# A change to a kernel

A Trainium2 kernel in raw Bass. Each change is traced through the code before it is run; then its result is given, and at the end why.

## The inputs

From the reference program:

~~~python
D_MODEL = 1024
BATCH = 1
SEQ = 256
DEPTH = 2
GRID_W = 64
CTX_LEN = 256
N_MIXERS = 3
Q_BLOCK = 128
ROPE_THETA = 10000.0
NORM_EPS = 1e-6
N_MOD = 6
MLA_HEADS = 8
MLA_Q_LORA = 512
MLA_KV_LORA = 256
MLA_NOPE = 128
MLA_ROPE = 64
MLA_V = 128
CONV_WIDTH = 3
CONV_DIM = D_MODEL
GQA_HEADS = 16
GQA_KV_HEADS = 8
GQA_HEAD_DIM = 128
MOE_GROUPS = 4
MOE_EXPERTS_PER_GROUP = 8
MOE_EXPERTS = MOE_GROUPS * MOE_EXPERTS_PER_GROUP
MOE_TOP_K = 2
MOE_FF = 512
MOE_BLOCK = 128
N_A_LAYERS = DEPTH // 2
N_B_LAYERS = DEPTH - N_A_LAYERS
RMS_EPS = 1e-6
GATED_NORM_EPS = 1e-5
SSM_EXPAND = 2
SSM_D_INNER = SSM_EXPAND * D_MODEL
SSM_HEAD_DIM = 64
SSM_N_HEADS = SSM_D_INNER // SSM_HEAD_DIM
SSM_N_GROUPS = 8
SSM_D_STATE = 128
SSM_CONV = 4
SSM_CHUNK = 128
SSM_CONV_DIM = SSM_D_INNER + 2 * SSM_N_GROUPS * SSM_D_STATE
SSM_IN_DIM = SSM_D_INNER + SSM_CONV_DIM + SSM_N_HEADS
ATT_PATTERNS = ((128, 1), (512, 4), (2048, 16))
ATT_N_GROUPS = len(ATT_PATTERNS)
ATT_HEAD_DIM = 128
def setup_inputs(seed=0):
    out = dict(first_inputs(seed))
    for name, value in second_inputs(seed + 1).items():
        if name != "x":
            out[name + "_2"] = value
    return out
def setup_inputs(seed=0):
    import zlib
    import numpy as np
    out = dict(_drawn_inputs(seed))
    spreads = {}
    factors = {'mla_g_q': 8.0,
     'mla_g_kv': 5.9,
     'a_norm_2': 3.796,
     'ssm_conv_b_2': 4.102,
     'ssm_d_2': 53.328,
     'ssm_norm_2': 5.718,
     'kv_norm_2': 8.0,
     'b_norm_2': 8.0,
     'ffn_norm_2': 5.367}
    for name, (base, spread) in spreads.items():
        noise = np.random.default_rng([zlib.crc32(name.encode()), seed]).standard_normal(out[name].shape)
        drawn = base * np.exp(spread * noise) if base else spread * noise
        out[name] = __import__('jax').numpy.asarray(drawn.astype(out[name].dtype))
    for name, factor in factors.items():
        out[name] = (out[name] * factor).astype(out[name].dtype)
    return out
~~~

## The kernel

This version passes the check below. Parts that the changes do not touch are left out, as marked.

~~~python
# ... lines 1 to 3 stand in the diff
from concourse import mybir
from concourse.alu_op_type import AluOpType as ALU
F32 = mybir.dt.float32
F32R = mybir.dt.float32r
I32 = mybir.dt.int32
U32 = mybir.dt.uint32
ACT = mybir.ActivationFunctionType
AX = mybir.AxisListType
P = 128
# ... lines 13 to 18 stand in the diff
CTX = 256
N_MOD = 6
# ... lines 21 to 23 left out
MLA_ROPE = 64
# ... lines 25 to 29 left out
GROUPS = 4
PER_GROUP = 8
EXPERTS = GROUPS * PER_GROUP
FF = 512
KF = FF // P
# ... lines 35 to 49 left out
ROPE_DIM = ATT_D // 4
# ... lines 51 to 57 left out
def column_layout():
    parts = [("cond", (KD, 2)), ("b_mod", (2, N_MOD * KD)), ("norm_mix", (2, KD)), ("norm_ffn", (2, KD)),
# ... lines 60 to 63 left out
    at, out = 0, {}
    for name, shape in parts:
# ... lines 66 to 68 left out
def row_layout():
    parts = [("route_bias_0", GROUPS + EXPERTS), ("route_bias_1", GROUPS + EXPERTS), ("first_4", GROUPS),
             ("first_8", PER_GROUP), ("count", P), ("dt_bias", HEADS), ("a_log", HEADS), ("d_skip", HEADS)]
    at, out = 0, {}
# ... lines 73 to 79 left out
class Signal:
    def __init__(self, sem, step=1):
        self.sem, self.step, self.n, self.values, self.known = sem, step, 0, {}, False
    def up(self, *key):
        self.n += self.step
        if key:
            self.mark(*key)
        return self.sem, self.step
    def mark(self, *key):
        assert self.known or key not in self.values, key
        assert not self.known or self.values[key] == self.n, key
        self.values[key] = self.n
    def at(self, *key):
        return self.sem, self.values[key] if self.known else 1
    def now(self):
        return self.sem, self.n
    def restart(self):
        self.n, self.known = 0, True
class Gate:
    def __init__(self, engine):
        self.engine, self.passed = engine, {}
    def wait_ge(self, sem, value):
        if value > self.passed.get(sem, 0):
            self.passed[sem] = value
            self.engine.wait_ge(sem, value)
# ... lines 105 to 113 left out
class Arena:
    def __init__(self, tensor, size, rounded):
        self.tensor, self.size, self.at, self.rounded = tensor, size, 0, rounded
    def take_twins(self, *shape):
        at = self.at
        plain = self.take(*shape)
        self.at = at
        return plain, self.take(*shape, tensor=self.rounded)
    def take_rounded(self, *shape):
        return self.take(*shape, tensor=self.rounded)
    def take(self, *shape, tensor=None):
        n = int(np.prod(shape))
        view = shaped((tensor or self.tensor)[:, self.at:self.at + n], shape)
        self.at += n
        assert self.at <= self.size, (self.at, self.size)
        return view
def shaped(view, shape):
    if len(shape) > 1:
        names = " ".join("abc"[:len(shape)])
        view = view.rearrange(f"p ({names}) -> p {names}", **dict(zip("abc", shape[:-1])))
    return view
def along(ap, n):
    return ap.unsqueeze(len(ap.shape)).broadcast_to([*ap.shape, n])
def across(ap, n, dim=1):
    shape = list(ap.shape)
    return ap.unsqueeze(dim).broadcast_to([*shape[:dim], n, *shape[dim:]])
class Banks:
    def __init__(self, psum, first):
        self.psum, self.first, self.table = psum, first, {}
        self.restart()
    def restart(self):
        self.turn, self.held, self.emptied = 0, set(), [self.first] * len(self.psum)
    def next(self, signal, *key):
        while self.turn in self.held:
            self.turn = (self.turn + 1) % len(self.psum)
        b, self.turn = self.turn, (self.turn + 1) % len(self.psum)
        (before, name), self.emptied[b], self.table[key] = self.emptied[b], (signal, key), b
        return self.psum[b], before.at(*name)
# ... lines 152 to 154 left out
        self.held.discard(self.table[key])
    def of(self, *key):
# ... lines 157 to 169 stand in the diff
        self.size = max(first + int(np.prod(shape)) for shape, first, *_ in pieces)
# ... lines 171 to 179 stand in the diff
        ring.landed[slot].mark(self.name)
    def landed(self):
        return self.ring.landed[self.number % RING].at(self.name)
    def cut(self, tensors, n=0):
        return [shaped(tensors[(self.number + n) % RING][:, first:first + int(np.prod(shape))], shape)
                for shape, first, *_ in self.pieces]
    def raw(self):
        return self.cut(self.ring.slots)
    def high(self):
        return self.cut(self.ring.rounded, 1)
    def low(self):
        return self.cut(self.ring.rounded)
# ... lines 192 to 198 stand in the diff
        ring, slot, n = self.ring, self.number % RING, self.size
        w.wait_ge(*self.k.act.at("high", self.name))
        e.tensor_tensor(ring.rounded[slot][:, 0:n].bitcast(F32R), ring.slots[slot][:, 0:n],
                        ring.rounded[(self.number + 1) % RING][:, 0:n], ALU.subtract
# ... lines 203 to 208 stand in the diff
        source = k.a["w_mod"][layer].rearrange("(k p) n -> p k n", p=P)
        self.chunks = {at: Chunk(k, ("w_mod", layer, at), ((KD, 512), 0, source[:, :, at * 512:(at + 1) * 512]), split=False)
                       for at in range(first, self.end)}
    def fetch(self, e, w, at):
        self.chunks[at].fetch(e, w)
    def open_tensor(self, e, w):
        k, key = self.k, ("mod", self.layer, self.first)
        _, emptied = k.banks.next(k.dve, *key)
        k.banks.hold(*key)
        w.wait_ge(*emptied)
    def step_tensor(self, e, w, at, turn=True):
        k, chunk = self.k, self.chunks[at]
        bank, emptied = k.banks.next(k.act, "mod row", self.layer, at)
        w.wait_ge(*emptied)
        w.wait_ge(*chunk.landed())
        (weights,) = chunk.raw()
        end = k.product(e, bank[0:2, :], lambda i: k.silu_cond[:, i, :], lambda i: weights[:, i, :], KD)
# ... lines 226 to 229 left out
    def turn_tensor(self, e, w, at):
        k, bank = self.k, self.k.banks.of("mod", self.layer, self.first)
# ... lines 232 to 235 left out
        end.then_inc(*k.pe.up("mod turn", self.layer, at))
# ... lines 237 to 239 left out
    def step_scalar(self, e, w, at):
        k = self.k
        w.wait_ge(*k.pe.at("mod row", self.layer, at))
        if at - 2 >= self.first:
            w.wait_ge(*k.pe.at("mod turn", self.layer, at - 2))
        bank = k.banks.of("mod row", self.layer, at)
        e.activation(self.row(at)[0:2, :], bank[0:2, :], ACT.Copy).then_inc(*k.act.up("mod row", self.layer, at))
    def close_vector(self, e, w):
        k, dve = self.k, self.k.dve
        tiles = slice(4 * self.first, 4 * self.end)
        bank = k.banks.of("mod", self.layer, self.first)
        out = bank[:, 2 * tiles.start:2 * tiles.stop].rearrange("p (m c) -> p m c", c=2)
        mod = k.mod[:, self.layer, :, :]
        w.wait_ge(*k.pe.at("mod turn", self.layer, self.end - 1))
        e.tensor_tensor(mod[:, tiles, :], out, along(k.col("b_mod")[:, self.layer, tiles], 2), ALU.add
                        ).then_inc(*dve.up("mod", self.layer, self.first))
        for which, (j, norm) in enumerate(((1, "norm_mix"), (4, "norm_ffn"))):
# ... lines 257 to 261 left out
class Squares:
    def __init__(self, k, name, T, buffers, per=1):
        self.k, self.name, self.T, self.buffers, self.per = k, name, T, buffers, per
# ... lines 265 to 270 left out
    def open_tensor(self, e, w):
        k = self.k
        _, emptied = k.banks.next(k.dve, "mean", self.name)
# ... lines 274 to 294 left out
class Kernel:
    def __init__(self, nc, ctx, a):
        self.nc, self.ctx, self.a = nc, ctx, a
        self.signals = []
        self.pe, self.act, self.dve, self.pool = (
            self.counted(n) for n in ("matmul_done", "scalar_done", "vector_done", "gpsimd_done"))
        self.constants = self.counted("constants_landed", 16)
        self.psum = [ctx.enter_context(nc.psum_tensor(f"bank_{i}", [P, BANK], F32)) for i in range(8)]
        self.banks = Banks(self.psum, (self.constants, ("constants",)))
        self.ring = Ring(self)
        self.layout, ncol = column_layout()
        self.row_at, nrow = row_layout()
        self.cols, self.rows = self.sb("cols", [P, ncol]), self.sb("rows", [P, nrow])
        self.mats = self.sb("mats", [P, len(MATS), P])
        self.X = self.sb("residual", [P, KD, SEQ + CTX])
        self.A, self.A_rounded = self.twins("normed", [P, KD, SEQ + CTX])
        self.rstd = self.sb("rstd", [P, SEQ + CTX])
        self.mod = self.sb("mod", [P, 2, N_MOD * KD, 2])
        self.gain = self.sb("gain", [P, 2, 2, KD, 2])
        self.silu_cond = self.sb("silu_cond", [P, KD, 2])
        self.arena_size = 17600
        self.arena_tensor, self.arena_rounded = self.twins("arena", [P, self.arena_size])
    def counted(self, name, step=1):
        self.signals.append(Signal(self.ctx.enter_context(self.nc.semaphore(name)), step))
        return self.signals[-1]
    def sb(self, name, shape, dt=F32):
        return self.ctx.enter_context(self.nc.sbuf_tensor(name, shape, dt))
    def twins(self, name, shape):
        at = -(-self.nc.sbuf_base // 32) * 32
# ... lines 324 to 328 left out
        at, shape = self.layout[name]
        return shaped(self.cols[:, at:at + int(np.prod(shape))], shape)
    def row(self, name):
        at, n = self.row_at[name]
# ... lines 333 to 349 left out
    def turn(self, e, out, in_, rows=P):
        return e.transpose(out, in_, self.mats[0:rows, 0, 0:rows])
    def product3(self, e, w, out, weights, values, n_k, ready, tiles=None, weights_move=False, start=True, stop=True):
# ... lines 353 to 363 left out
    def linear3_tensor(self, e, w, chunk, tag, first, n, values, n_k, T, empties, tiles=None, after=None):
        pe, (high,), (low,) = self.pe, chunk.high(), chunk.low()
# ... lines 366 to 378 left out
        bank, emptied = self.banks.next(self.dve, "mean", name)
# ... lines 380 to 402 left out
            e.tensor_tensor(low(k).bitcast(F32R), value(k), high(k), ALU.subtract).then_inc(*self.dve.up(tag, "low", k))
# ... lines 404 to 415 left out
        halves = [(c, slice(c * SEQ, (c + 1) * SEQ)) for c in range(T // SEQ)]
# ... lines 417 to 451 left out
    def __init__(self, k):
        self.k = k
# ... lines 454 to 471 left out
def k_flat(view):
    return view.rearrange("p a b -> p (a b)")
# ... lines 474 to 477 left out
        ar = k.arena()
        self.CQ = ar.take(4, T)
        ar.at = 0
        self.S = [ar.take(BANK) for _ in range(4)]
# ... lines 482 to 489 left out
        self.raw = self.KN[:, 0, :]
# ... lines 491 to 495 left out
        self.first = Modulation(k, 0, 0, 4, lambda at: early[at % 2])
# ... lines 497 to 519 left out
        self.turned = k.rstd[:, 0:SEQ]
    def probs(self, h):
        banks, T = self.k.banks, self.T
# ... lines 523 to 526 left out
        for at in range(3):
# ... lines 528 to 533 left out
        for chunk in self.w_uq:
# ... lines 535 to 537 left out
        for at in range(7, 12):
            self.rest.fetch(e, w, at)
        for chunk in self.w_o:
# ... lines 541 to 543 left out
        pe, act, dve, banks = k.pe, k.act, k.dve, k.banks
        self.first.open_tensor(e, w)
        k.mean_tensor(e, w, "mla in", k.A, KD, T, D)
        for at in range(4):
# ... lines 548 to 551 left out
        high, low = self.w_dkv.high(), self.w_dkv.low()
# ... lines 553 to 573 left out
        for c, chunk in enumerate(self.w_uq):
# ... lines 575 to 652 left out
        parts = (lambda i: self.O_high[:, i, :]), (lambda i: self.O_low[:, i, :])
# ... lines 654 to 657 left out
        for n, chunk in enumerate(self.w_o):
# ... lines 659 to 663 left out
        pe, act, dve, banks = k.pe, k.act, k.dve, k.banks
        for at, n, view in ((0, SEQ, self.cos), (SEQ, SEQ, self.sin), (2 * SEQ, P, self.rot)):
# ... lines 666 to 670 left out
        for at in range(3):
# ... lines 672 to 739 left out
        pe, act, dve, pool, banks = k.pe, k.act, k.dve, k.pool, k.banks
# ... lines 741 to 754 left out
        for buf, n_k, name, gain in ((self.CQ, 4, "cq", "g_q"), (self.CKV, 2, "ckv", "g_kv")):
# ... lines 756 to 771 left out
            e.tensor_tensor(src[:, 0:SEQ], src[:, 0:SEQ], self.turned[:, :], ALU.add).then_inc(*dve.up("turned", name))
        rotate("k", self.raw, act.at("ckv", 2))
        half = MLA_ROPE
# ... lines 775 to 825 left out
class Moe:
    def __init__(self, k, layer, T, cap, before):
        self.k, self.layer, self.T, self.cap, self.before, a = k, layer, T, cap, before, k.a
# ... lines 829 to 831 left out
        self.y_rows = k.nc.dram_tensor(f"y_rows_{layer}", [n_blocks * EXPERTS * cap, D], F32, kind="Internal").ap()
        self.router = k.counted(f"router_landed_{layer}", 16)
        self.rows_out = [k.counted(f"rows_stored_{layer}_{j}", 16) for j in range(2)]
        self.y_out = [k.counted(f"y_stored_{layer}_{j}", 16) for j in range(2)]
# ... lines 836 to 840 left out
        ar = k.arena()
# ... lines 842 to 858 left out
        self.ep, self.e_bias, self.e_sc, self.eq8 = (ar.take(NT, PER_GROUP) for _ in range(4))
        self.hot = [ar.take(NT, PER_GROUP) for _ in range(2)]
        self.both = ar.take(NT, EXPERTS)
        self.ranks, self.loads, self.most = ar.take(NT, EXPERTS), ar.take(EXPERTS), ar.take(1)
# ... lines 863 to 895 stand in the diff
        pe, act, dve, pool, banks = k.pe, k.act, k.dve, k.pool, k.banks
# ... lines 897 to 905 left out
        bank, emptied = banks.next(dve, key, "logits")
# ... lines 907 to 914 left out
        for t in range(NT):
            for half in range(2):
# ... lines 917 to 920 left out
                end.then_inc(*pe.up(key, "row", t, half))
        fill(2, 5)
        bank, emptied = banks.next(dve, key, "ranks")
# ... lines 924 to 935 left out
        bank, emptied = banks.next(dve, key, "index")
        w.wait_ge(*emptied)
        w.wait_ge(*dve.at(key, "slots"))
        self.index_tensor(e, bank).then_inc(*pe.up(key, "index"))
# ... lines 940 to 982 stand in the diff
        def sum_after(t):
            if t >= 0:
                self.squares.tokens_tensor(e, w, t, slice(t * P, (t + 1) * P), t == SEQ // P - 1)
        for t in range(NT):
            for half in range(2):
# ... lines 988 to 992 left out
                end.then_inc(*pe.up(key, "out", t, half))
# ... lines 994 to 1007 left out
    def turned_tensor(self, e, bank, j, lo, hi):
        cap = self.cap
        for i in range(lo, hi):
            end = self.k.turn(e, bank[:, (i - lo) * cap:(i - lo + 1) * cap],
                              self.xe[0:cap, j, :].rearrange("c (p k) -> c k p", k=KD)[:, i, :], cap)
        return end
    def gate_tensor(self, e, bank, weights, j):
        cap = self.cap
        for n in range(KF):
            end = self.k.product(e, bank[:, n * cap:(n + 1) * cap],
                                 lambda i: weights[:, i, :].rearrange("p (f n) -> p n f", n=KF)[:, n, :],
                                 lambda i: self.xt[:, j, i * cap:(i + 1) * cap], KD)
        return end
    def down_tensor(self, e, bank, n, h, v, start=True, stop=False):
        for i in range(KF):
            end = e.matmul(bank[0:self.cap, :], self.h_tile(h, i).bitcast(F32R),
                           v[:, i, n * 512:(n + 1) * 512].bitcast(F32R), start=start and i == 0, stop=stop and i == KF - 1)
        return end
    def scalar(self, e, w):
        k, layer, T, NT, cap, key = self.k, self.layer, self.T, self.NT, self.cap, self.key
        pe, act, dve, pool, banks = k.pe, k.act, k.dve, k.pool, k.banks
# ... lines 1029 to 1047 left out
        for t in range(NT):
            if t >= 2:
                w.wait_ge(*self.rows_out[t % 2].at(t - 2))
            for half in range(2):
                w.wait_ge(*pe.at(key, "row", t, half))
                e.activation(self.rows[:, t % 2, half * 512:(half + 1) * 512], banks.of(key, "row", t, half)[:, :], ACT.Copy
                             ).then_inc(*act.up(key, "row", t, half))
# ... lines 1055 to 1057 left out
            w.wait_ge(*dve.at(key, "shifted", name))
            e.activation(x, x, ACT.Exp).then_inc(*act.up(key, "exp", name))
# ... lines 1060 to 1087 stand in the diff
        for t in range(SEQ // P):
# ... lines 1089 to 1098 stand in the diff
        k.meet(w, self.before)
        for i in range(KD):
            for c in range(T // SEQ):
                cols = slice(c * SEQ, (c + 1) * SEQ)
# ... lines 1103 to 1163 left out
        bank = banks.of(key, "ranks")
# ... lines 1165 to 1196 left out
        dve.mark(key, "slots")
        w.wait_ge(*pool.at(key, "index zero"))
        w.wait_ge(*pe.at(key, "index"))
# ... lines 1200 to 1229 stand in the diff
        for t, pair in enumerate(self.ga):
            w.wait_ge(*self.back[t].at("both"))
# ... lines 1232 to 1235 left out
            for half in range(2):
                bank, c = banks.of(key, "out", t, half), t * P // SEQ
                w.wait_ge(*pe.at(key, "out", t, half))
# ... lines 1239 to 1243 left out
                dve.mark(key, "out", t, half)
        k.mean_vector(e, w, ("moe", layer), SEQ, NORM_EPS)
        k.root_vector(e, w, ("moe", layer), SEQ)
        dve.mark("end", key)
    def slot_vector(self, e, j, t, n):
# ... lines 1249 to 1257 stand in the diff
    def gpsimd(self, e, w):
        k, layer, T, NT, cap, key = self.k, self.layer, self.T, self.NT, self.cap, self.key
        pe, act, dve, pool, banks = k.pe, k.act, k.dve, k.pool, k.banks
        k.meet(w, self.before)
        e.memset(self.index, 0).then_inc(*pool.up(key, "index zero"))
        w.wait_ge(*dve.at(key, "index"))
        for t in (NT - 2, NT - 1):
# ... lines 1265 to 1277 stand in the diff
            offset = bass.IndirectOffsetOnAxis(ap=self.dest[j][:, t:t + 1].bitcast(U32), axis=0)
            return e.indirect_dma_start(out=self.ga[t][j], out_offset=None, in_=source, in_offset=offset)
        for t in range(NT):
            for j in range(2):
                step = self.back[t].up()
                with e.If(over > 0):
                    fetch_rows(self.y_rows, t, j).then_inc(*step)
                with e.Else():
                    fetch_rows(self.y_rows[0:EXPERTS * cap, :], t, j).then_inc(*step)
            self.back[t].mark("both")
# ... lines 1288 to 1294 stand in the diff
        e.wait_ge(*self.y_out[1].at(last))
        e.wait_ge(*self.gathered[0].at(last - 1))
        e.wait_ge(*self.gathered[1].at(last))
# ... lines 1298 to 1303 left out
    def more_count(self, name, it, off):
        n, turns = self.n_blocks - 1, len(self.turns)
# ... lines 1306 to 1308 left out
    def more_end(self, e, it):
        turns = len(self.turns)
        e.wait_ge(*self.more_count("matmul", it, turns + 4))
        e.wait_ge(*self.more_count("scalar", it, 4))
        e.wait_ge(*self.more_count("vector", it, turns + 4))
# ... lines 1314 to 1318 left out
    def more_views(self):
        ring = self.k.ring
        shape = lambda v, n_k: v[:, :].rearrange("p (k n) -> p k n", k=n_k)
        views = [shape(ring.slots[0], KD), shape(ring.slots[1], KD), shape(ring.slots[2], KF)]
        return views, shape(ring.rounded[2], KF)
    def more_sync(self, e, w):
# ... lines 1325 to 1327 left out
        views, _ = self.more_views()
        with e.If(self.more_flag(e) > 0):
            self.more_begin(e)
            self.more_ready(e)
            with e.Fori(0, self.n_blocks - 1, 1) as n:
                with e.Fori(0, EXPERTS, 1) as x:
                    e.wait_ge(*self.more_count("matmul", n * EXPERTS + x, 0))
                    for view, source in zip(views, (self.gate, self.up, self.down)):
                        e.dma_start(view, source[bass.ds(x, 1)].rearrange("x p k n -> p (x k) n")
                                    ).then_inc(self.more["landed"].sem, 16)
            e.wait_ge(*self.more_count("matmul", (self.n_blocks - 1) * EXPERTS, 0))
    def more_tensor(self, e):
        if isinstance(e, Count):
            return
        more, psum, turns = self.more, self.k.psum, len(self.turns)
        views, low = self.more_views()
# ... lines 1344 to 1367 left out
    def more_scalar(self, e):
        if isinstance(e, Count):
            return
        more, psum, cap, turns = self.more, self.k.psum, self.cap, len(self.turns)
        views, _ = self.more_views()
# ... lines 1373 to 1396 left out
        more, psum, cap, turns = self.more, self.k.psum, self.cap, len(self.turns)
        views, low = self.more_views()
# ... lines 1399 to 1433 left out
        more, cap = self.more, self.cap
# ... lines 1435 to 1449 left out
    def __init__(self, k, before):
        self.k, self.before, a = k, before, k.a
        ar = k.arena()
        self.C, self.V = ar.take(KD, SEQ), ar.take(2, SEQ + 2)
        (self.Z, self.Z_low), self.Z_high = ar.take_twins(KD, SEQ), ar.take_rounded(KD, SEQ)
        order = [part * D + half for half in (0, 512) for part in (1, 2, 0)]
        self.w_in = [k.weights(("conv in", n), a["conv_w_in"][0], KD, n, 512) for n in order]
        self.w_out = [k.weights(("conv out", n), a["conv_w_out"][0], KD, n * 512, 512) for n in range(2)]
        self.x_parts = k.parts_of_A()
        self.squares = Squares(k, "conv out", SEQ, [k.rstd[:, 0:SEQ], k.rstd[:, SEQ:]])
        self.tiles = [((first // P) // KD, (first // P) % KD) for first in order]
# ... lines 1461 to 1465 left out
        for chunk in self.w_in + self.w_out:
# ... lines 1467 to 1469 left out
        act, dve, banks = k.act, k.dve, k.banks
        k.meet(w, self.before)
        for chunk, (part, first) in zip(self.w_in, self.tiles):
# ... lines 1473 to 1475 left out
        parts = (lambda i: self.Z_high[:, i, :]), (lambda i: self.Z_low[:, i, :])
# ... lines 1477 to 1480 left out
        for n, chunk in enumerate(self.w_out):
# ... lines 1482 to 1486 left out
        pe, act, dve, banks, taps = k.pe, k.act, k.dve, k.banks, k.col("conv_w")
# ... lines 1488 to 1493 left out
        for n, (part, first) in enumerate(self.tiles):
# ... lines 1495 to 1514 left out
        pe, act, dve, pool, banks, taps = k.pe, k.act, k.dve, k.pool, k.banks, k.col("conv_w")
# ... lines 1516 to 1523 left out
        for n, (part, first) in enumerate(self.tiles):
# ... lines 1525 to 1557 left out
    def __init__(self, k, before):
        self.k, self.before = k, before
        ar = k.arena()
        self.squares = Squares(k, "between", SEQ, [ar.take(SEQ), ar.take(SEQ)])
# ... lines 1562 to 1590 left out
        self.k, self.before, a = k, before, k.a
        self.NC = NC = SEQ // CHUNK
        self.mask_landed = k.counted("ssm_mask_landed", 16)
        ar = k.arena()
# ... lines 1595 to 1625 left out
        for chunk in self.w_z + self.w_xbc + [self.w_dt] + self.w_out:
# ... lines 1627 to 1629 left out
        pe, act, dve, pool, banks = k.pe, k.act, k.dve, k.pool, k.banks
        k.meet(w, self.before)
        for n, chunk in enumerate(self.w_z):
# ... lines 1633 to 1960 left out
    def __init__(self, k, layer, before):
        self.k, self.layer, self.before, self.key, a = k, layer, before, ("ffn", layer), k.a
        ar = k.arena()
        self.pad = FFN_CONV - 1
        (self.H, self.H_low), self.H_high = ar.take_twins(KFF, SEQ), ar.take_rounded(KFF, SEQ)
        self.PB, self.acc = ar.take(4, 2, SEQ + self.pad), ar.take(4, 2, SEQ)
        w_up = a["ffn_w_up_2"][layer].rearrange("(k p) (j n) -> p k j n", p=P, j=2)
        self.w_up = [Chunk(k, ("ffn up", layer, n), ((KD, 256), 0, w_up[:, :, 0, n * 256:(n + 1) * 256]),
                           ((KD, 256), KD * 256, w_up[:, :, 1, n * 256:(n + 1) * 256])) for n in range(KFF // 2)]
        w_down = a["ffn_w_down_2"][layer].rearrange("(k p) n -> p k n", p=P)
        self.down = [(0, KFF % 4)] + [(f, 4) for f in range(KFF % 4, KFF, 4)]
        self.w_down = [Chunk(k, ("ffn down", layer, n), ((n_k, D), 0, w_down[:, first:first + n_k, :]))
                       for n, (first, n_k) in enumerate(self.down)]
        self.x_parts = k.parts_of_A()
        self.squares = Squares(k, ("ffn out", layer), SEQ, [k.rstd[:, 0:SEQ], k.rstd[:, SEQ:]])
# ... lines 1976 to 2372 left out
class Finish:
    def __init__(self, k, before):
        self.k, self.before = k, before
        self.stored = k.counted("result_stored", 16)
# ... lines 2377 to 2380 left out
    def scalar(self, e, w):
        k = self.k
        w.wait_ge(*k.dve.at("final 2"))
        e.dma_start(k.a["y"].rearrange("(k p) t -> p k t", p=P), k.A[:, :, 0:SEQ]).then_inc(*self.stored.up("result"))
        w.wait_ge(*self.stored.at("result"))
    def vector(self, e, w):
# ... lines 2387 to 2393 left out
        w.wait_ge(*self.stored.at("result"))
    def gpsimd(self, e, w):
        w.wait_ge(*self.stored.at("result"))
def build(nc, a):
    with ExitStack() as ctx:
# ... lines 2399 to 2431 left out
            program(Count())
# ... lines 2433 to 2439 stand in the diff
            block.scalar(scalar)
# ... lines 2441 to 2445 left out
def _constants():
# ... lines 2447 to 2461 left out
    half = MLA_ROPE // 4
# ... lines 2463 to 2466 left out
    half = ROPE_DIM // 2
# ... lines 2468 to 2477 left out
def _vectors(v):
    f = np.float32
    tiles = lambda x: np.moveaxis(x.reshape(*x.shape[:-1], -1, P), -1, 0)
    taps = lambda x: np.moveaxis(tiles(x), -2, -1)
    parts = {"cond": np.stack([tiles(v["c"][0]), tiles(v["c_ctx"])], -1), "b_mod": tiles(v["b_mod"]),
# ... lines 2483 to 2515 left out
~~~

## The check

Each version is built for the chip and then run in the instruction-level simulator with its race detector on. The run must end, and the outputs must be finite and agree with the reference within bounds. A version can fail by a data race, a semaphore race, a deadlock, NaN or inf, wrong values, a read of memory that it has not written, or a refusal by the build. The simulator fills memory that was never written with NaN and refuses most reads of bytes that still belong to an earlier tile. The race detector takes semaphore waits and drains, with what follows from them, as order. Queue order serves between TensorE's matmuls and transposes, except in the row-tile case below; on another engine it does not order a compute instruction's write after an earlier compute instruction's read, whatever the distance. It also counts as data races, when nothing orders them, two engines on one PSUM bank and 32-partition quadrant, reads included; two matmuls from different row tiles of one tiling mode into one bank and quadrant; and two Pool instructions in which different Q7 cores both read or both write the same 16 partitions, the cores being counted from each operand's start partition. A wait on an engine's compute instruction covers its earlier compute instructions. Most reads of SBUF or PSUM bytes last written under another tensor's name are refused, padding included.

## Change 1, to the kernel above

~~~diff
--- before.py
+++ after.py
@@ -1,3 +1,4 @@
+import itertools
 from contextlib import ExitStack
 import numpy as np
 import concourse.bass as bass
@@ -13,6 +14,8 @@
 BANK = 512
 SLOT = 4096
 RING = 6
+HALF = SLOT // 2
+RAW = 8
 D = 1024
 KD = D // P
 SEQ = 256
@@ -157,13 +160,20 @@
         return self.psum[self.table[key]]
 class Ring:
     def __init__(self, k):
-        self.k, self.number = k, 0
+        self.k = k
         self.slots, self.rounded = zip(*[k.twins(f"ring_{i}", [P, SLOT]) for i in range(RING)])
         self.landed = [k.counted(f"ring_landed_{i}", 16) for i in range(RING)]
-    def freed(self, number):
-        if number < RING:
-            return self.k.constants.at("constants")
-        return self.k.pe.at("free", number - RING)
+        self.half_landed = [k.counted(f"half_landed_{i}", 16) for i in range(RAW)]
+        self.restart()
+    def restart(self):
+        self.number, self.half, self.freed = 0, 0, [(self.k.constants, ("constants",))] * RING
+        self.halves = {}
+    def close_halves(self):
+        for area in sorted(self.halves, key=lambda n: self.halves[n][1][1]):
+            self.freed[area // 2] = self.halves[area]
+        self.halves = {}
+    def half_of(self, tensors, area):
+        return tensors[area // 2][:, (area % 2) * HALF:(area % 2 + 1) * HALF]
 class Chunk:
     def __init__(self, k, name, *pieces, split=True):
         self.k, self.ring, self.name, self.pieces, self.split = k, k.ring, name, pieces, split
@@ -171,9 +181,13 @@
         self.number = 0
     def fetch(self, e, w):
         ring = self.ring
-        self.number, ring.number = ring.number, ring.number + (2 if self.split else 1)
+        self.number = ring.number
         slot = self.number % RING
-        w.wait_ge(*ring.freed(self.number))
+        signal, key = ring.freed[slot]
+        w.wait_ge(*signal.at(*key))
+        for n in range(2 if self.split else 1):
+            self.before, ring.freed[ring.number % RING] = ring.freed[ring.number % RING], (self.k.pe, ("free", ring.number))
+            ring.number += 1
         for shape, first, source, *part in self.pieces:
             view = shaped(ring.slots[slot][:, first:first + int(np.prod(shape))], shape)
             e.dma_start(part[0](view) if part else view, source).then_inc(*ring.landed[slot].up())
@@ -192,7 +206,8 @@
     def round_scalar(self, e, w):
         ring, n = self.ring, self.size
         w.wait_ge(*self.landed())
-        w.wait_ge(*ring.freed(self.number + 1))
+        signal, key = self.before
+        w.wait_ge(*signal.at(*key))
         e.activation(ring.rounded[(self.number + 1) % RING][:, 0:n].bitcast(F32R), ring.slots[self.number % RING][:, 0:n],
                      ACT.Copy).then_inc(*self.k.act.up("high", self.name))
     def rest_vector(self, e, w):
@@ -203,6 +218,42 @@
                         ).then_inc(*self.k.dve.up("low", self.name))
     def ready(self):
         return self.k.act.at("high", self.name), self.k.dve.at("low", self.name)
+class Half:
+    def __init__(self, k, name, n_k, source):
+        self.k, self.ring, self.name, self.n_k, self.source, self.number = k, k.ring, name, n_k, source, 0
+    def shaped(self, view):
+        return view.rearrange("p (k n) -> p k n", k=self.n_k)
+    def fetch(self, e, w):
+        ring, pe = self.ring, self.k.pe
+        self.number, ring.half = ring.half, ring.half + 1
+        self.raw, self.high = self.number % RAW, RAW + self.number % (2 * RING - RAW)
+        fresh, fresh_high = (self.raw // 2, self.raw), (self.high // 2, self.high)
+        signal, key = self.freed(fresh)
+        self.signal_high, self.key_high = self.freed(fresh_high)
+        self.set_freed(fresh, "half free")
+        self.set_freed(fresh_high, "half high free")
+        w.wait_ge(*signal.at(*key))
+        e.dma_start(self.shaped(ring.half_of(ring.slots, self.raw)), self.source
+                    ).then_inc(*ring.half_landed[self.raw].up(self.name))
+    def freed(self, place):
+        return self.ring.halves.get(place[1], self.ring.freed[place[0]])
+    def set_freed(self, place, what):
+        self.ring.halves[place[1]] = (self.k.pe, (what, self.number))
+    def round_scalar(self, e, w):
+        ring = self.ring
+        w.wait_ge(*ring.half_landed[self.raw].at(self.name))
+        w.wait_ge(*self.signal_high.at(*self.key_high))
+        e.activation(ring.half_of(ring.rounded, self.high).bitcast(F32R), ring.half_of(ring.slots, self.raw), ACT.Copy
+                     ).then_inc(*self.k.act.up("half high", self.number))
+    def rest_vector(self, e, w):
+        ring = self.ring
+        w.wait_ge(*self.k.act.at("half high", self.number))
+        e.tensor_tensor(ring.half_of(ring.rounded, self.raw).bitcast(F32R), ring.half_of(ring.slots, self.raw),
+                        ring.half_of(ring.rounded, self.high), ALU.subtract).then_inc(*self.k.dve.up("half low", self.number))
+    def parts(self):
+        ring = self.ring
+        return (self.shaped(ring.half_of(ring.rounded, self.high)).bitcast(F32R),
+                self.shaped(ring.half_of(ring.rounded, self.raw)).bitcast(F32R))
 class Modulation:
     def __init__(self, k, layer, first, steps, row):
         self.k, self.layer, self.first, self.end, self.row = k, layer, first, first + steps, row
@@ -863,33 +914,42 @@
         self.tmp, self.step = ar.take(NT, EXPERTS), ar.take(NT)
         self.slot, self.named = ar.take(2, NT * cap), ar.take(2, NT * EXPERTS)
         keep = ar.at
-        self.xe, self.xt = ar.take(2, D), ar.take(2, KD * cap)
-        self.yb, self.act_h = ar.take(2, D), ar.take(KF * cap)
+        self.xe, self.yb = ar.take(2, D), ar.take(2, D)
+        spare = ar.at
+        self.xt_high, self.xt_low = ar.take_rounded(KD, cap), ar.take_rounded(KD, cap)
+        self.h = ar.take(FF)
+        self.ht_high, self.ht_low = ar.take_rounded(KF, cap), ar.take_rounded(KF, cap)
+        ar.at = spare
+        self.xt, self.act_h = ar.take(2, KD * cap), ar.take(KF * cap)
         self.h_high, self.h_low = ar.take_rounded(KF * cap), ar.take_rounded(KF * cap)
-        self.w_high = ar.take_rounded(KF, D)
+        self.w_high = k.A_rounded[:, :, :].rearrange("p k t -> p (k t)").rearrange("p (k n) -> p k n", k=KF)
         ar.at = keep
         self.ga = [[ar.take(D) for _ in range(2)] for _ in range(NT)]
         self.squares = Squares(k, ("moe", layer), SEQ, [ar.take(KD, P), ar.take(KD, P)])
         self.gate, self.up = (a[n][layer].rearrange("x (p k) n -> x p k n", p=P) for n in ("moe_w_gate", "moe_w_up"))
         self.down = a["moe_w_down"][layer].rearrange("x (p k) n -> x p k n", p=P)
-        self.chunks = []
+        self.gates, self.ups, self.downs = [], [], []
         for x in range(EXPERTS):
-            self.chunks.append([Chunk(k, (name, layer, x), (shape, 0, view[x]), split=False) for name, view, shape in (
-                ("gate", self.gate, (KD, FF)), ("up", self.up, (KD, FF)), ("down", self.down, (KF, D)))])
+            for name, view, n_k, to in (("gate", self.gate, KD // 2, self.gates), ("up", self.up, KD // 2, self.ups),
+                                        ("down", self.down, KF // 2, self.downs)):
+                to.append([Half(k, (name, layer, x, half), n_k, view[x][:, half * n_k:(half + 1) * n_k, :])
+                           for half in range(2)])
+        self.halves = []
+        for x in range(EXPERTS + 1):
+            self.halves += self.gates[x] + self.ups[x] if x < EXPERTS else []
+            self.halves += self.downs[x - 1] if x else []
         self.per_bank = min(KD, BANK // cap)
         self.turns = [(lo, min(KD, lo + self.per_bank)) for lo in range(0, KD, self.per_bank)]
         self.key = ("moe", layer)
-    def low(self, chunk):
-        return chunk.low()[0]
     def h_tile(self, h, i):
         return h[:, i * self.cap:(i + 1) * self.cap]
     def sync(self, e, w):
         if self.ahead:
             for at in range(12):
                 self.ahead.fetch(e, w, at)
-        for chunks in self.chunks:
-            for chunk in chunks:
-                chunk.fetch(e, w)
+        for half in self.halves:
+            half.fetch(e, w)
+        self.k.ring.close_halves()
         self.more_sync(e, w)
     def tensor(self, e, w):
         k, layer, T, NT, cap, key = self.k, self.layer, self.T, self.NT, self.cap, self.key
@@ -940,43 +1000,66 @@
         fill(10, 2)
         if self.ahead:
             self.ahead.close_tensor(e, w)
-        def turned(x):
-            for n, (lo, hi) in enumerate(self.turns):
+        def turn_x(x):
+            for n in range(2):
                 bank, emptied = banks.next(dve, key, "xt", x, n)
                 w.wait_ge(*emptied)
                 w.wait_ge(*self.gathered[x % 2].at(x))
-                self.turned_tensor(e, bank, x % 2, lo, hi).then_inc(*pe.up(key, "xt", x, n))
-            pe.mark(key, "turned", x)
-        def gate_up(x):
-            for which, (name, owner) in enumerate((("gate", act), ("up", dve))):
-                chunk = self.chunks[x][which]
-                bank, emptied = banks.next(owner, key, name, x)
-                w.wait_ge(*emptied)
-                w.wait_ge(*chunk.landed())
-                w.wait_ge(*dve.at(key, "xt", x))
-                self.gate_tensor(e, bank, chunk.raw()[0], x % 2).then_inc(*pe.up(key, name, x))
-                pe.mark("free", chunk.number)
+                self.turned_tensor(e, bank, x % 2, 4 * n, 4 * n + 4).then_inc(*pe.up(key, "xt", x, n))
+        def turn_h(x):
+            bank, emptied = banks.next(dve, key, "ht", x)
+            w.wait_ge(*emptied)
+            w.wait_ge(*dve.at(key, "h", x))
+            h = self.h[0:cap, :].rearrange("c (p k) -> c k p", k=KF)
+            for i in range(KF):
+                end = k.turn(e, bank[:, i * cap:(i + 1) * cap], h[:, i, :], cap)
+            end.then_inc(*pe.up(key, "ht", x))
+        def passes(half, outs, first, high, low, x_low, start, stop):
+            number, (w_high, w_low) = half.number, half.parts()
+            cuts = [(out, i, n) for n, out in enumerate(outs) for i in range(half.n_k)]
+            w.wait_ge(*act.at("half high", number))
+            for out, i, n in cuts:
+                e.matmul(out, high[:, first + i, :].bitcast(F32R), w_high[:, i, n * 512:(n + 1) * 512],
+                         start=start and i == 0, stop=False)
+            w.wait_ge(*x_low)
+            for out, i, n in cuts:
+                end = e.matmul(out, low[:, first + i, :].bitcast(F32R), w_high[:, i, n * 512:(n + 1) * 512], start=False,
+                               stop=False)
+            end.then_inc(*pe.up("half high free", number))
+            w.wait_ge(*dve.at("half low", number))
+            for out, i, n in cuts:
+                end = e.matmul(out, high[:, first + i, :].bitcast(F32R), w_low[:, i, n * 512:(n + 1) * 512], start=False,
+                               stop=stop and i == half.n_k - 1)
+            end.then_inc(*pe.up("half free", number))
+        def gate_up(x, name, halves, owner, event):
+            bank, emptied = banks.next(owner, key, event, x)
+            w.wait_ge(*emptied)
+            w.wait_ge(*act.at(key, "xt high", x))
+            for n, half in enumerate(halves):
+                passes(half, [bank[0:cap, :]], n * half.n_k, self.xt_high, self.xt_low, dve.at(key, "xt", x, 1), n == 0, n == 1)
+            pe.mark(key, name, x)
         def down(x):
-            chunk = self.chunks[x][2]
-            low = self.low(chunk)
-            w.wait_ge(*act.at(key, "h high", x))
+            outs = []
             for n, owner in enumerate((dve, act)):
                 bank, emptied = banks.next(owner, key, "y", x, n)
                 w.wait_ge(*emptied)
-                self.down_tensor(e, bank, n, self.h_high, self.w_high)
-                w.wait_ge(*dve.at(key, "low", x))
-                end = self.down_tensor(e, bank, n, self.h_high, low, start=False)
-                if n == 1:
-                    end.then_inc(*pe.up("free", chunk.number))
-                w.wait_ge(*dve.at(key, "h low", x))
-                self.down_tensor(e, bank, n, self.h_low, self.w_high, start=False, stop=True
-                                 ).then_inc(*pe.up(key, "y", x, n))
-        turned(0)
-        for x in range(EXPERTS):
-            gate_up(x)
+                outs.append(bank[0:cap, :])
+            w.wait_ge(*act.at(key, "ht high", x))
+            for n, half in enumerate(self.downs[x]):
+                passes(half, outs, n * half.n_k, self.ht_high, self.ht_low, dve.at(key, "ht", x), n == 0, n == 1)
+            pe.mark(key, "y", x)
+        turn_x(0)
+        for x in range(EXPERTS + 1):
+            if x < EXPERTS:
+                gate_up(x, "gate", self.gates[x], act, "silu")
+            if x:
+                turn_h(x - 1)
+            if x < EXPERTS:
+                gate_up(x, "up", self.ups[x], dve, "h")
             if x + 1 < EXPERTS:
-                turned(x + 1)
-            down(x)
+                turn_x(x + 1)
+            if x:
+                down(x - 1)
         w.wait_ge(*dve.at(key, "flag"))
         self.more_tensor(e)
         self.squares.open_tensor(e, w)
@@ -1060,28 +1143,56 @@
         fill(2, 5)
         fill(7, 3)
         fill(10, 2)
+        splits = iter(self.halves)
+        def split(n):
+            for _ in range(n):
+                for half in itertools.islice(splits, 1):
+                    half.round_scalar(e, w)
+        def turn_x(x):
+            for n in range(2):
+                w.wait_ge(*pe.at(key, "xt", x, n))
+                e.activation(self.xt_high[:, 4 * n:4 * n + 4, :].bitcast(F32R), self.turned_view(banks.of(key, "xt", x, n), 4),
+                             ACT.Copy).then_inc(*act.up(key, "xt high", x, n))
+            act.mark(key, "xt high", x)
+        def turn_h(x):
+            w.wait_ge(*pe.at(key, "ht", x))
+            e.activation(self.ht_high.bitcast(F32R), self.turned_view(banks.of(key, "ht", x), KF), ACT.Copy
+                         ).then_inc(*act.up(key, "ht high", x))
+        def silu(x):
+            w.wait_ge(*pe.at(key, "gate", x))
+            if x:
+                w.wait_ge(*pe.at(key, "ht", x - 1))
+            e.activation(self.h[0:cap, :], banks.of(key, "silu", x)[0:cap, :], ACT.Silu).then_inc(*act.up(key, "silu", x))
+        def result(x):
+            w.wait_ge(*pe.at(key, "y", x))
+            if x >= 2:
+                w.wait_ge(*self.y_out[x % 2].at(x - 2))
+            e.activation(self.yb[0:cap, x % 2, 512:], banks.of(key, "y", x, 1)[0:cap, :], ACT.Copy
+                         ).then_inc(*act.up(key, "y", x, 1))
         def store(x):
             w.wait_ge(*dve.at(key, "y", x, 0))
             w.wait_ge(*act.at(key, "y", x, 1))
-            e.dma_start(self.y_rows[x * cap:(x + 1) * cap, :], self.yb[0:cap, x % 2, :]
-                        ).then_inc(*self.y_out[x % 2].up(x))
-        for x in range(EXPERTS):
-            j, chunk = x % 2, self.chunks[x][2]
-            w.wait_ge(*chunk.landed())
+            e.dma_start(self.y_rows[x * cap:(x + 1) * cap, :], self.yb[0:cap, x % 2, :]).then_inc(*self.y_out[x % 2].up(x))
+        turn_x(0)
+        split(3)
+        for x in range(EXPERTS + 1):
+            if x >= 2:
+                result(x - 2)
+            split(1)
+            if x >= 2:
+                store(x - 2)
+            split(1)
             if x:
-                w.wait_ge(*pe.at(key, "y", x - 1, 1))
-            self.down_scalar(e, chunk).then_inc(*act.up(key, "high", x))
-            w.wait_ge(*pe.at(key, "gate", x))
+                turn_h(x - 1)
+            split(2)
+            if x + 1 < EXPERTS:
+                turn_x(x + 1)
+            if x < EXPERTS:
+                silu(x)
             if x:
-                w.wait_ge(*dve.at(key, "h low", x - 1))
-            e.activation(self.act_h, banks.of(key, "gate", x)[:, 0:KF * cap], ACT.Silu).then_inc(*act.up(key, "gate", x))
-            w.wait_ge(*dve.at(key, "h", x))
-            e.activation(self.h_high.bitcast(F32R), self.act_h, ACT.Copy).then_inc(*act.up(key, "h high", x))
-            w.wait_ge(*pe.at(key, "y", x, 1))
-            if x >= 2:
-                w.wait_ge(*self.y_out[j].at(x - 2))
-            e.activation(self.yb[0:cap, j, 512:], banks.of(key, "y", x, 1)[0:cap, :], ACT.Copy).then_inc(*act.up(key, "y", x, 1))
-            store(x)
+                split(2)
+        result(EXPERTS - 1)
+        store(EXPERTS - 1)
         w.wait_ge(*dve.at(key, "flag"))
         self.more_scalar(e)
         self.then.prepare_scalar(e, w)
@@ -1089,10 +1200,8 @@
             self.squares.square_scalar(e, w, t, k.X[:, :, t * P:(t + 1) * P], dve.at(key, "out", t, 1))
         k.root_scalar(e, w, ("moe", layer), SEQ)
         act.mark("end", key)
-    def down_scalar(self, e, chunk):
-        n = KF * D
-        return e.activation(self.w_high.rearrange("p k n -> p (k n)").bitcast(F32R),
-                            k_flat(chunk.raw()[0]), ACT.Copy)
+    def turned_view(self, bank, n):
+        return bank[:, 0:n * self.cap].rearrange("p (k c) -> p k c", k=n)
     def vector(self, e, w):
         k, layer, T, NT, cap, key = self.k, self.layer, self.T, self.NT, self.cap, self.key
         pe, act, dve, pool, banks = k.pe, k.act, k.dve, k.pool, k.banks
@@ -1200,30 +1309,47 @@
         e.tensor_copy(self.index[0:cap, 0:EXPERTS], banks.of(key, "index")[0:cap, 0:EXPERTS]).then_inc(*dve.up(key, "index"))
         if self.ahead:
             self.ahead.close_vector(e, w)
-        def turned(x):
-            for n, (lo, hi) in enumerate(self.turns):
-                w.wait_ge(*pe.at(key, "xt", x, n))
-                e.tensor_copy(self.xt[:, x % 2, lo * cap:hi * cap], banks.of(key, "xt", x, n)[:, 0:(hi - lo) * cap]
-                              ).then_inc(*dve.up(key, "xt", x, n))
-            dve.mark(key, "xt", x)
-        turned(0)
-        for x in range(EXPERTS):
-            j, chunk = x % 2, self.chunks[x][2]
-            w.wait_ge(*act.at(key, "high", x))
-            self.down_vector(e, chunk).then_inc(*dve.up(key, "low", x))
+        splits = iter(self.halves)
+        def split(n):
+            for _ in range(n):
+                for half in itertools.islice(splits, 1):
+                    half.rest_vector(e, w)
+        def turn_x(x):
+            for n in range(2):
+                tiles = slice(4 * n, 4 * n + 4)
+                w.wait_ge(*act.at(key, "xt high", x, n))
+                e.tensor_tensor(self.xt_low[:, tiles, :].bitcast(F32R), self.turned_view(banks.of(key, "xt", x, n), 4),
+                                self.xt_high[:, tiles, :], ALU.subtract).then_inc(*dve.up(key, "xt", x, n))
+        def turn_h(x):
+            w.wait_ge(*act.at(key, "ht high", x))
+            e.tensor_tensor(self.ht_low.bitcast(F32R), self.turned_view(banks.of(key, "ht", x), KF), self.ht_high, ALU.subtract
+                            ).then_inc(*dve.up(key, "ht", x))
+        def gated(x):
             w.wait_ge(*pe.at(key, "up", x))
-            w.wait_ge(*act.at(key, "gate", x))
-            e.tensor_tensor(self.act_h, self.act_h, banks.of(key, "up", x)[:, 0:KF * cap], ALU.mult
+            w.wait_ge(*act.at(key, "silu", x))
+            e.tensor_tensor(self.h[0:cap, :], self.h[0:cap, :], banks.of(key, "h", x)[0:cap, :], ALU.mult
                             ).then_inc(*dve.up(key, "h", x))
-            dve.mark(key, "up", x)
-            w.wait_ge(*act.at(key, "h high", x))
-            e.tensor_tensor(self.h_low.bitcast(F32R), self.act_h, self.h_high, ALU.subtract).then_inc(*dve.up(key, "h low", x))
+        def result(x):
+            w.wait_ge(*pe.at(key, "y", x))
+            if x >= 2:
+                w.wait_ge(*self.y_out[x % 2].at(x - 2))
+            e.tensor_copy(self.yb[0:cap, x % 2, 0:512], banks.of(key, "y", x, 0)[0:cap, :]).then_inc(*dve.up(key, "y", x, 0))
+        turn_x(0)
+        split(3)
+        for x in range(EXPERTS + 1):
+            if x >= 2:
+                result(x - 2)
+            split(2)
+            if x:
+                turn_h(x - 1)
+            split(2)
             if x + 1 < EXPERTS:
-                turned(x + 1)
-            w.wait_ge(*pe.at(key, "y", x, 0))
-            if x >= 2:
-                w.wait_ge(*self.y_out[j].at(x - 2))
-            e.tensor_copy(self.yb[0:cap, j, 0:512], banks.of(key, "y", x, 0)[0:cap, :]).then_inc(*dve.up(key, "y", x, 0))
+                turn_x(x + 1)
+            if x < EXPERTS:
+                gated(x)
+            if x:
+                split(2)
+        result(EXPERTS - 1)
         w.wait_ge(*dve.now())
         self.more_vector(e)
         self.then.prepare_vector(e, w)
@@ -1249,9 +1375,6 @@
         count, cap = self.k.row("count"), self.cap
         return e.tensor_scalar(self.slot[:, j, t * cap:(t + 1) * cap], count[:, 0:cap], float(n * cap),
                                self.pos[j][:, t:t + 1], ALU.add, ALU.is_equal)
-    def down_vector(self, e, chunk):
-        return e.tensor_tensor(k_flat(self.low(chunk)).bitcast(F32R), k_flat(chunk.raw()[0]), k_flat(self.w_high),
-                               ALU.subtract)
     def gather(self, e, j, index, source):
         offset = bass.IndirectOffsetOnAxis(ap=index.bitcast(U32), axis=0)
         return e.indirect_dma_start(out=self.xe[0:self.cap, j, :], out_offset=None, in_=source, in_offset=offset)
@@ -1265,13 +1388,13 @@
             w.wait_ge(*self.rows_out[t % 2].at(t))
         for x in range(EXPERTS):
             if x >= 2:
-                w.wait_ge(*pe.at(key, "turned", x - 2))
+                w.wait_ge(*pe.at(key, "xt", x - 2, 1))
             self.gather(e, x % 2, self.index[0:cap, x:x + 1], self.f_rows).then_inc(*self.gathered[x % 2].up(x))
         w.wait_ge(*self.y_out[0].at(EXPERTS - 2))
         w.wait_ge(*self.y_out[1].at(EXPERTS - 1))
         w.wait_ge(*dve.at(key, "flag"))
         w.wait_ge(*dve.at(key, "y", EXPERTS - 1, 0))
-        w.wait_ge(*pe.at(key, "y", EXPERTS - 1, 1))
+        w.wait_ge(*pe.at(key, "y", EXPERTS - 1))
         w.wait_ge(*act.at(key, "y", EXPERTS - 1, 1))
         over = self.more_gpsimd(e)
         def fetch_rows(source, t, j):
@@ -1288,7 +1411,7 @@
         pool.mark("end", key)
     def more_begin(self, e):
         k, key, last = self.k, self.key, EXPERTS - 1
-        e.wait_ge(*k.pe.at(key, "y", last, 1))
+        e.wait_ge(*k.pe.at(key, "y", last))
         e.wait_ge(*k.act.at(key, "y", last, 1))
         e.wait_ge(*k.dve.at(key, "y", last, 0))
         e.wait_ge(*self.y_out[0].at(last - 1))
@@ -2433,7 +2556,7 @@
         for signal in k.signals:
             signal.restart()
         k.banks.restart()
-        k.ring.number = 0
+        k.ring.restart()
         with nc.Block() as block:
             block.sync(sync)
             block.tensor(tensor)
~~~

### Trace

1. The hunks, in order.
- Imports and constants: `import itertools`, `HALF` = 2048, `RAW` = 8.
- `Ring`: `freed` becomes a per-slot list of (signal, key); adds eight `half_landed` semaphores, `halves`, `close_halves`, `half_of`.
- `Chunk.fetch` and `round_scalar`: use that list, with `self.before` for the high slot.
- New `Half`: raw area `number % 8` (slots 0 to 3), high area `8 + number % 4` (slots 4 and 5).
- `Moe.__init__`: `xt_high`, `xt_low`, `h`, `ht_high`, `ht_low` over the area of `xt`, `act_h`, `h_high`, `h_low`; `w_high` moves to `A_rounded`; weights become 192 halves.
- `sync`, `tensor`, `scalar`, `vector`: new expert pipeline with banks `xt`, `silu`, `h`, `ht`, `y`.
- `gpsimd`, `more_begin`: waits renamed. `build`: `ring.restart()`.

2. Does `Chunk.fetch` still wait for the right slot? It takes `ring.freed[slot]` before the loop replaces it. For a split chunk the loop's last trip leaves `self.before` as the former owner of slot number+1, which `round_scalar` waits for. The keys `("free", number)` keep their numbering. `self.constants` exists before `Ring(self)` calls `restart`. This closes.

3. Do the halves leave the slots in a correct state? Fetch order is g0 u0, then g1 u1 d0, and so on, ending in d31: 4 + 31*6 - 4 + 2 = 188 is a suspect sum. Directly: 32 experts with 6 halves make 192, numbers 0 to 191. PE consumes gate(x), up(x), down(x-1), the same order. `close_halves` sorts by number, so each slot gets its latest event: slot 3 gets 191, slot 4 gets high 189, slot 5 gets high 191. A wait on PE covers earlier PE work. This closes.

4. Shapes. A gate half is 4*512 = 2048 and a down half 2*1024 = 2048, each one `HALF`. Gate now gives `[cap, 512]`, with f natural along the columns. `turn_h` views it as `"c (p k) -> c k p"` with k=4, and `down` is `"x (p k) n"`, so f = 4p+k on both sides. Each matmul has lhsT `[128, cap]`, rhs `[128, 512]`, one 2 KiB bank. `start` holds at the first half and i=0 of each output bank, `stop` at the last tile of the last pass. Values agree.

5. Arena. The new spare area is 24*cap + 512 columns, the overlay is 28*cap, and the 4096 columns of `w_high` leave. `A_rounded` has 8*512 = 4096 = 4*1024 columns. No growth needs a sum. The bodies that read `w_high` in the overflow path are left out.

6. Are `xt_high` and `h` overwritten early, being single? ACT writes `xt_high` for x+1 after PE `xt` of x+1, queued on PE behind `up(x)`, the last reader. `silu(x)` waits for `pe.at(key, "ht", x - 1)`, whose PE instruction waited for DVE's `h`. Both close.

7. Is there a deadlock in the split counts? ACT does 3 splits, then 4 at x=0 (numbers 3 to 6), then 6 per trip.
- x=0: 6 needs high free 2, in `up(0)`, which needs halves 0 to 3 only.
- x=1: 7, 8, `turn_h(0)`, 9, 10, `turn_x(2)`, `silu(1)`, 11, 12. Number 10 needs high free 6 in `up(1)`, and 12 needs high free 8 in `down(0)`, whose `ht high` is already issued.
- x=2: 13, 14, then 15, 16, then 17, 18; 18 needs high free 14 in `down(1)`, after `turn_h(1)`. The same pattern repeats.
- x=31: after x=30 the count is 187; 187 to 191 follow, and `islice` returns nothing once the iterator is empty.
DVE runs the same numbers in the same places. No cycle appears.

8. Banks. Seven are taken per trip. With eight free, `silu(x)` waits for `y(x-3,1)`, `ht(x-1)` for `silu(x-1)`, `y(x-1,1)` for `y(x-2,0)`; all come from earlier consumer work. ACT reads an `xt` bank first and DVE waits for `act.at(key, "xt high", x, n)`, so the two never share a bank unordered.

9. The raw areas. DMA number n waits for `("half free", n-8)`. That increment is on the last matmul of the third pass, after `w.wait_ge(*dve.at("half low", number))`, so ACT's and DVE's reads of the raw bytes are behind it. This closes, and one `half_landed` semaphore per area has its increments ordered likewise.

10. The high areas. Three parties touch them: ACT writes, PE reads, and DVE reads in `rest_vector`:
`e.tensor_tensor(..., ring.half_of(ring.slots, self.raw), ring.half_of(ring.rounded, self.high), ALU.subtract)`.
ACT's next write of the area waits only for `signal_high`, which is `("half high free", n-4)`. In `passes` that increment is
`end.then_inc(*pe.up("half high free", number))`, and only the following line is `w.wait_ge(*dve.at("half low", number))`.
Does the free event cover DVE's read of the same half? PE's waits before it are `act.at("half high", number)` and `x_low`.

11. Real numbers: half 0 and half 4, both in area 8 (slot 4, columns 0 to 2047).
- ACT: `turn_x(0)`, split 0, 1, 2; at x=0 split 3, then 4. Split 4 waits for `half_landed[4]` and PE `("half high free", 0)`.
- PE: that increment comes after `xt` 0, act `half high` 0 and dve `("xt", 0, 1)`.
- DVE: `turn_x(0)` issues `("xt", 0, 1)`, and only then does `split(3)` issue rest 0, which reads area 8. PE's wait covers DVE up to `xt`, not rest 0.

12. Could another path order them? The landing of half 4 is a first use of raw area 4, so its DMA waits for an event older than the experts. Splits 1, 2 and 3 on ACT wait for landings and old slot frees. The first ACT wait on DVE inside the loop is `store`, at x=2. High free 1 would bring in DVE low 0, since PE waited for it, but split 4 waits for high free 0 only. Thus rest 0's read of area 8 and split 4's write have no order. The same gap recurs in general between n-4 and n, because high free n-4 covers DVE only through low n-5 along that path. The Trainium skill's overview page says engines run in parallel and synchronize only through semaphores, so timing gives no order here.

13. Remaining places. The gather waits for `xt` of x-2, both halves read by then. `ga` writes wait for PE `y` 31, ACT and DVE `y`, and both `y_out`. `yb` writes wait for `y_out` of x-2. These close.

14. Weighing. Deadlock, values, names and space close on the printed lines. One fault stands: the high area is declared free by PE before DVE has finished reading it, and ACT then overwrites it. It is met at half 4 of the first expert phase on every schedule, as order is judged by semaphores. The forecast is a data race in SBUF between DVE's `rest_vector` and ACT's `round_scalar`.

Verdict before the run: it fails with a data race (chance of passing: 6 in 100).

### Result

The version failed with a data race.

~~~text
RaceCondition: Single-core race (core 0)
WRITE(ring_4_rounded_53) without proper synchronization with prior op READ(ring_4_rounded_53) which is DVE instruction #338, but this WRITE is only synchronized with DVE instructions through #337.
Prior Instruction I-20561 : DVE TensorTensor wait:S[scalar_done]>=177 out=[dt.float32r@ring_0_rounded_49_set:[[4096, 128], [1, 2048]]] in=[dt.float32@ring_0_set:[[4096, 128], [1, 2048]], dt.float32@ring_4_rounded_53_set:[[4096, 128], [1, 2048]]] op=AluOpType.subtract  update:S[vector_done]++1
Current Instruction I-16782 : ACT Activation wait:S[matmul_done]>=189 out=[dt.float32r@ring_4_rounded_53_set:[[4096, 128], [1, 2048]]] in=[dt.float32@ring_2_set:[[4096, 128], [1, 2048]], 0, 1, 0] func=ActivationFunctionType.Copy  update:S[scalar_done]++1
~~~

## Trying a fix

Steps 10 to 12 found it: DVE #338 is rest 0, reading `ring_4` beside `ring_0`; the ACT write is split 4, from `ring_2`. Its `matmul_done>=189` is `("half high free", 0)`, covering DVE only through #337, `("xt", 0, 1)`. The repair waits for DVE before that increment, which also covers `close_halves`.

~~~diff
--- before.py
+++ after.py
@@ -1023,9 +1023,9 @@
                          start=start and i == 0, stop=False)
             w.wait_ge(*x_low)
+            w.wait_ge(*dve.at("half low", number))
             for out, i, n in cuts:
                 end = e.matmul(out, low[:, first + i, :].bitcast(F32R), w_high[:, i, n * 512:(n + 1) * 512], start=False,
                                stop=False)
             end.then_inc(*pe.up("half high free", number))
-            w.wait_ge(*dve.at("half low", number))
             for out, i, n in cuts:
                 end = e.matmul(out, high[:, first + i, :].bitcast(F32R), w_low[:, i, n * 512:(n + 1) * 512], start=False,
~~~

Every high-free event now follows DVE's low of the same half, so both the next rounding and later chunk loads are ordered after the read. Counts, sums and space stay. The new risk is a cycle, but low n needs only high n and earlier work: 6x+2 is issued on DVE before `turn_h`, and 6x in the previous trip. A fault in left-out lines, likely the overflow path, could still show. Chance of passing: 83 in 100.

The patched version passed the check.

The pass confirms that no other fault stops this version; it was not run on a chip. The patch cures the fault: `half high free` now follows DVE's read. It gives up the overlap of the second group of matmuls with DVE's subtraction. Another place is `set_freed`, naming `"half free"` for the high area too; that was not run. The remark on the overflow path guessed at left-out lines.

## Why change 1 failed

The deciding rule is on the Trainium skill's overview page: engines run in parallel and synchronize only through semaphores. Before the change, ACT rewrote `w_high` only after `pe.at(key, "y", x - 1, 1)`, and PE had by then waited for DVE's `low` of expert x - 1. A chip is exposed too: a late DVE would subtract another half's rounded weights.

The trace in hindsight. The forecast was right; steps 10 to 12 decided it.

Step 12 is false in "The same gap recurs in general" and "only through low n-5". `half high free` 4 follows a wait for DVE `("xt", 1, 1)`, issued after rest 6, so the rests of halves 4, 5 and 6 are covered. The wait for `("ht", 0)` likewise covers half 8. Half 9 is covered as well: before split 13, ACT's `result(0)` waits for PE's `y` of expert 0, which follows PE's wait for `half low` 9. Halves 1 and 2 share the gap of half 0.

Step 10's "waits only for `signal_high`" leaves out the wait for `half_landed`, which step 11 names; for split 4 that wait does not reach rest 0.

Step 3's "This closes" was too quick: `half high free` 189, which frees slot 4, did not by itself cover DVE's rest 189. In the patched version it does. That step's 188 it corrected itself to 192. The passing run settles the deadlock and bank doubts for the simulator.

To carry over. When a change frees a shared buffer early, on one reader's event, list every engine that reads the buffer. Check that the next writer's waits reach each of those reads, starting with the first reuse.
